# A change to a kernel

A Trainium2 kernel in raw Bass. Each change is traced through the code before it is run; then its result is given, and at the end why.

## The inputs

From the reference program:

~~~python
D_MODEL = 1024
BATCH = 1
SEQ = 256
DEPTH = 2
NORM_EPS = 1e-6
D_FF = 2816
FFN_RES_SCALE = 0.5
A_HEADS = 8
A_HEAD_DIM = 64
A_PATTERNS = ((128, 1), (512, 4), (2048, 16))
A_BLOCK = 128
B_HEADS = 4
B_HEAD_DIM = 128
B_CONV = 4
B_CHUNK = 64
C_D_INNER = 2 * D_MODEL
C_HEAD_DIM = 64
C_HEADS = C_D_INNER // C_HEAD_DIM
C_GROUPS = 4
C_STATE = 128
C_CONV = 4
C_CHUNK = 64
A_WIDTH = A_HEADS * A_HEAD_DIM
B_WIDTH = B_HEADS * B_HEAD_DIM
EVEN_IN = 3 * A_WIDTH + 4 * B_WIDTH + 2 * B_HEADS
C_XBC = C_D_INNER + 2 * C_GROUPS * C_STATE
ODD_IN = C_D_INNER + C_XBC + C_HEADS
N_EVEN = (DEPTH + 1) // 2
N_ODD = DEPTH // 2
CTX_LEN = 256
GRID_W = 64
N_MIXERS = 3
DA_HEADS = 8
DA_HEAD_DIM = 64
DA_V_DIM = 2 * DA_HEAD_DIM
ROPE_F = DA_HEAD_DIM // 4
ROPE_THETA = 10000.0
Q_BLOCK = 128
FN_GROUPS = 8
FN_GROUP_DIM = D_MODEL // FN_GROUPS
HY_ORDER = 2
HY_EMB = 33
HY_BANDS = (HY_EMB - 1) // 2
HY_FILTER_HIDDEN = 64
HY_SIN_FREQ = 1.0
HY_FAST_DECAY = 0.3
HY_SLOW_DECAY = 1.5
TOP_K = 2
def setup_inputs(seed=0):
    out = dict(first_inputs(seed))
    for name, value in second_inputs(seed + 1).items():
        if name != "x":
            out[name + "_2"] = value
    return out
def setup_inputs(seed=0):
    import zlib
    import numpy as np
    out = dict(_drawn_inputs(seed))
    spreads = {}
    factors = {'odd_conv_b': 3.726,
     'ada_b_2': 2.765,
     'norm1_g_2': 8.0,
     'norm2_g_2': 7.253,
     'attn_lq1_2': 64.0,
     'attn_lk1_2': 64.0,
     'attn_lq2_2': 5.387,
     'attn_lk2_2': 4.903,
     'attn_subln_g_2': 8.0,
     'fnet_b_o_2': 59.048,
     'final_g_2': 8.131}
    for name, (base, spread) in spreads.items():
        noise = np.random.default_rng([zlib.crc32(name.encode()), seed]).standard_normal(out[name].shape)
        drawn = base * np.exp(spread * noise) if base else spread * noise
        out[name] = jnp.asarray(drawn.astype(out[name].dtype))
    for name, factor in factors.items():
        out[name] = (out[name] * factor).astype(out[name].dtype)
    return out
~~~

## The kernel

This version passes the check below. Parts that the changes do not touch are left out, as marked.

~~~python
from contextlib import ExitStack
import concourse.bass as bass
from concourse import mybir
F32 = mybir.dt.float32
F32R = mybir.dt.float32r
I32 = mybir.dt.int32
U32 = mybir.dt.uint32
ALU = mybir.AluOpType
ACT = mybir.ActivationFunctionType
AX_X = mybir.AxisListType.X
P = 128
TOKENS = 256
TB = TOKENS // P
DM = 1024
DC = DM // P
BANK = 512
# ... lines 17 to 21 left out
GRAN = SLOT // 2
SPLITS = 4
# ... lines 24 to 37 left out
N_EXPERTS = 8
MOE_SLOTS = 3 * DM * FF2 // (P * SLOT)
MAX_EXTRA = 3
# ... lines 41 to 63 left out
class Count:
# ... lines 65 to 68 left out
    def __call__(self, sem, k=1):
        self.at[sem.name] = self.at.get(sem.name, 0) + k
        return self.last(sem)
# ... lines 72 to 75 left out
    def last(self, sem, back=0):
        v = self.at.get(sem.name, 0) - back
        return v if self.block is None else v + self.block * self.per[sem.name]
# ... lines 79 to 95 left out
    for tb in range(TB):
# ... lines 97 to 103 left out
    for tb in range(TB):
# ... lines 105 to 112 left out
    for tb in range(TB):
# ... lines 114 to 119 left out
def build_block_kernel(nc, t, const, out):
    ctx = ExitStack()
    with ctx:
# ... lines 123 to 127 left out
        w_hi = sb("w_hi", [P, SPLITS, GRAN], F32R)
        w_lo = sb("w_lo", [P, SPLITS, GRAN], F32R)
        act_hi = sb("act_hi", [P, 16, TOKENS], F32R)
        act_lo = sb("act_lo", [P, 16, TOKENS], F32R)
        h = sb("h", [P, TB, DM])
        xn = sb("xn", [P, TB, DM])
        xt = sb("xt", [P, 2 * DM])
        sg = sb("sg", [P, 2 * BANK])
        hp = sb("hp", [P, 2 * BANK])
        wbc = sb("wbc", [P, DM])
# ... lines 138 to 146 left out
        rt = sb("rt", [P, 16])
        rstd = sb("rstd", [P, 16])
        modt = sb("modt", [P, 64])
        eid = sb("eid", [1, 13], I32)
        ssq = sb("ssq", [P, 16])
# ... lines 152 to 159 left out
        ps = ctx.enter_context(nc.psum_tensor("ps", [P, 8, BANK], F32))
# ... lines 161 to 166 left out
        def banks(b, k=1):
            return ps[:, b:b + k, :].rearrange("p b n -> p (b n)")
# ... lines 169 to 173 left out
        gran_used = sem("gran_used")
        dve_link = sem("dve_link")
# ... lines 176 to 191 left out
        br_done = sem("br_done")
        bt_done = sem("bt_done")
        hh_done = sem("hh_done")
        ht_done = sem("ht_done")
        nhi_done = sem("nhi_done")
# ... lines 197 to 199 left out
        act_sum = sem("act_sum")
# ... lines 201 to 318 left out
        def plan_up(w, n0, width, split=True):
# ... lines 320 to 482 left out
        def _(sp):
# ... lines 484 to 488 left out
            def load(s):
                src, chunks, width, _ = slots[s]
# ... lines 491 to 495 left out
            for s in range(n_slots):
                if s in row_loads:
# ... lines 498 to 500 left out
                    sp.dma_start(wbc[:], row.partition_broadcast(P)).then_inc(wbc_in, 16)
# ... lines 502 to 527 left out
            for tb in range(TB):
                sp.wait_ge(fin, n(fin))
                sp.dma_start(out[0, tb * P:(tb + 1) * P, :], xn[:, tb, :]).then_inc(out_done, 16)
            sp.wait_ge(out_done, n(out_done, 32))
        @block.gpsimd
        def _(pool):
            n = Count()
            def modulation(l):
# ... lines 536 to 541 left out
                for j in range(24):
                    n(ada_sum, 4 if l == 0 and j < 8 else 2)
                    if j + 2 < 24:
                        pool.wait_ge(ada_sum, n.last(ada_sum))
                        load(j + 2)
            def link(ins):
                ins.then_inc(rope_link, 1)
                pool.wait_ge(rope_link, n(rope_link))
# ... lines 550 to 596 left out
            link(pool.tensor_scalar(rstd[:, 4:6], ssq[:, 4:6], 1.0 / DM, EPS, ALU.mult, ALU.add))
            pool.tensor_tensor(rstd[:, 4:6], rstd[:, 4:6], w8(47, 1).to_broadcast([P, TB]), ALU.pow).then_inc(da_rstd, 1)
# ... lines 599 to 604 left out
            for i, (x, at) in enumerate(((da_k, 2), (xn, 0))):
# ... lines 606 to 609 left out
            for u in range(TB * DA_HEADS):
                pool.wait_ge(da_oc, u + 1)
                link(pool.tensor_tensor(rstd[:, u:u + 1], ssq[:, u:u + 1], rt[:, u:u + 1], ALU.add))
                pool.tensor_tensor(rstd[:, u:u + 1], rstd[:, u:u + 1], w8(47, 1), ALU.pow).then_inc(da_rstd, 1)
# ... lines 614 to 616 left out
            for k in range(2):
                c = slice(4 * k, 4 * k + 4)
# ... lines 619 to 646 left out
            for k in range(2):
                for tb in range(TB):
                    at = pos_i[:, 2 * k + tb:2 * k + tb + 1]
                    pool.indirect_dma_start(out=every_in, out_offset=bass.IndirectOffsetOnAxis(ap=at, axis=0),
                                            in_=xn[:, tb, :], in_offset=None).then_inc(rows_moved, 16)
# ... lines 652 to 660 left out
            last = pool.value_load(eid[0:1, 12:13], min_val=N_EXPERTS - 1, max_val=N_EXPERTS + MAX_EXTRA - 1)
            pool.wait_ge(rows_back, last * 16)
# ... lines 663 to 687 left out
        def granule(s, j):
            _, chunks, width, _ = slots[s]
            return chunks // 2, width, j * (chunks // 2) * width
        def nw(l, j):
            return colv[:, V_NW + 48 * l + 8 * j:V_NW + 48 * l + 8 * j + 8]
        def grans(width):
            return 4 if width == BANK else 2
        @block.scalar
        def _(act):
            n = Count()
            gp = [0]
            ahead = [0]
            def hi(k):
                for g in range(gp[0] + ahead[0], gp[0] + k):
                    s = g // 2
                    if g % 2 == 0:
                        act.wait_ge(w_landed[s % RING], n.ring(16 * (s // RING + 1)))
                    c, width, o = granule(s, g % 2)
                    if g >= SPLITS:
                        act.wait_ge(gran_used, n.gran(g - SPLITS + 1))
                    act.activation(w_hi[:, g % SPLITS, 0:c * width], w_raw[:, s % RING, o:o + c * width],
                                   ACT.Copy).then_inc(hi_done, 1)
                gp[0] += k
                ahead[0] = 0
            def hi_ahead(k):
                hi(k)
                gp[0] -= k
                ahead[0] = k
            def sqrt_stats(k):
                act.wait_ge(ms_done, n(ms_done))
                act.activation(rt[:, 0:k], ms[:, 0:k], ACT.Sqrt).then_inc(rt_done, 1)
            def sum_squares(src, waits=None):
                for tb in range(TB):
                    if waits:
                        act.wait_ge(*waits[tb])
                    act.activation(xn[:, tb, :], src(tb), ACT.Square, accum_out=ssq[:, tb:tb + 1]).then_inc(sq_done, 1)
                sqrt_stats(TB)
            def split_banks(rounds=1, scale=None):
                for r in range(rounds):
                    for b in range(4):
                        act.wait_ge(tp_done, n(tp_done))
                        c = 8 * r + 2 * b
                        if scale is None:
                            act.activation(act_hi[:, c:c + 2, :], ps[:, 4 + b, :].rearrange("p (c n) -> p c n", c=2),
                                           ACT.Copy).then_inc(ahi_done, 1)
                            continue
                        for i in range(2):
                            ins = act.activation(act_hi[:, c + i, :], ps[:, 4 + b, i * TOKENS:(i + 1) * TOKENS], ACT.Copy,
                                                 scale=scale(c + i))
                        ins.then_inc(ahi_done, 1)
            def h_split(tb, half, col, bank):
                act.wait_ge(ht_done, n(ht_done))
                for i in range(4):
                    c = 4 * half + i
                    ins = act.activation(act_hi[:, c, tb * P:(tb + 1) * P], ps[:, bank + i // 2, (i % 2) * P:(i % 2 + 1) * P], ACT.Copy,
                                         scale=col[:, c:c + 1])
                    if i % 2:
                        ins.then_inc(nhi_done, 1)
            def post_sums(tb):
                if tb == 0:
                    act.wait_ge(br_done, n(br_done))
                else:
                    act.wait_ge(gran_used, tail_end[0])
                act.activation(xn[:, tb, :], banks(2 * tb, 2), ACT.Square, accum_out=ssq[:, tb:tb + 1]).then_inc(act_sum, 1)
                act.wait_ge(act_sum, n(act_sum))
                act.activation(rt[:, tb:tb + 1], ssq[:, tb:tb + 1], ACT.Sqrt, bias=epsc[:, 0:1], scale=1.0 / DM).then_inc(bt_done, 1)
            def pre_sums(after_post=True):
                for tb in range(TB):
                    if after_post:
                        act.wait_ge(hh_done, n(hh_done, 2))
                    ins = act.activation(xn[:, tb, :], h[:, tb, :], ACT.Square, accum_out=ssq[:, 2 + tb:3 + tb])
                ins.then_inc(act_sum, 1)
                act.wait_ge(act_sum, n(act_sum))
                act.activation(rt[:, 2:4], ssq[:, 2:4], ACT.Sqrt, bias=epsc[:, 0:1], scale=1.0 / DM).then_inc(bt_done, 1)
            tail_end = [0]
            def boundary(col, late):
                tail_end[0] = gp[0]
                act.activation(epsc[:, 1:2], epsc[:, 0:1], ACT.Sqrt)
# ... lines 766 to 774 stand in the diff
                act.activation(epsc[:, 1:2], epsc[:, 0:1], ACT.Silu)
            def start(col, late=0):
                act.wait_ge(boot, BOOT)
                act.wait_ge(rows_c, 1)
                hi(2)
                h_split(0, 0, col, 6)
                h_split(0, 1, col, late)
                hi(2)
                h_split(1, 0, col, 6)
                h_split(1, 1, col, 2)
                pre_sums(after_post=False)
                act.activation(epsc[:, 1:2], epsc[:, 0:1], ACT.Silu)
            def y_high(tb, base, bank, scale, shift):
                t = slice(tb * P, (tb + 1) * P)
                act.wait_ge(tp_done, n.last(tp_done) + 1)
                for c in range(4):
                    ins = act.activation(lat_y[:, c, t], ps[:, bank, c * P:(c + 1) * P], ACT.Identity,
                                         scale=modv[:, scale + c:scale + c + 1], bias=modv[:, shift + c:shift + c + 1])
                ins.then_inc(act_link, 1)
                act.wait_ge(act_link, n(act_link))
                act.activation(act_hi[:, base:base + 4, t], lat_y[:, 0:4, t], ACT.Copy).then_inc(ahi_done, 1)
                act.wait_ge(xt_done, n(xt_done))
                act.activation(act_hi[:, base + 4:base + 8, t], lat_y[:, 4:8, t], ACT.Copy).then_inc(ahi_done, 1)
                n(tp_done, 2)
            def to_attention():
                tail_end[0] = gp[0]
# ... lines 801 to 821 left out
            def context(i):
                if i == 1:
                    act.wait_ge(ctx_in, 16)
                    for tb in range(TB):
                        act.activation(xn[:, tb, :], ctx_x[:, tb, :], ACT.Square, accum_out=ssq[:, 4 + tb:5 + tb]).then_inc(sq_done, 1)
                if i == len(steps(FF1)):
                    act.wait_ge(mod_red, CTX_EVICTED)
                    for b in range(4):
                        act.activation(act_hi[:, 2 * b:2 * b + 2, :], ctx_y[:, 2 * b:2 * b + 2, :], ACT.Copy).then_inc(ahi_done, 1)
            def gated(ff, tbs=TB, beside=None, scaled=False, led=False):
                s = steps(ff)
                def hidden(i):
                    c = s[i][1] // P
                    act.wait_ge(hid_t, n(hid_t))
                    src = banks(6, tbs)[:, 0:c * tbs * P].rearrange("p (c n) -> p c n", c=c)
                    base = 8 + 4 * (i % 2)
                    act.activation(act_hi[:, base:base + c, 0:tbs * P], src, ACT.Copy).then_inc(hhi_done, 1)
                for i, (_, width) in enumerate(s):
                    per = grans(width)
# ... lines 841 to 847 left out
                    act.wait_ge(gran_used, n.gran(gp[0] - per))
# ... lines 849 to 852 left out
                    if scaled:
                        for tb in range(tbs):
                            ins = act.activation(sg[:, tb * BANK:tb * BANK + width], ps[:, 4 + tb, 0:width], ACT.Silu,
                                                 scale=rn[:, tb:tb + 1])
                        ins.then_inc(silu_done, 1)
                    else:
                        act.activation(sg[:, 0:tbs * BANK].rearrange("p (b n) -> p b n", b=tbs)[:, :, 0:width],
                                       ps[:, 4:4 + tbs, 0:width], ACT.Silu).then_inc(silu_done, 1)
# ... lines 861 to 867 left out
            def even():
                base = gp[0] - 4
                ends = [4, 8, 12, 14, 18, 22, 26, 30]
                def out(k):
                    j = EV_ORDER[k]
                    act.wait_ge(gran_used, base + ends[k])
# ... lines 874 to 900 left out
                def exps(i):
                    act.wait_ge(at_mx, n(at_mx))
                    for tb, k in ((0, slice(0, P)), (1, slice(P, 3 * P))):
                        ins = act.activation(a_s[:, i % 2, k], a_s[:, i % 2, k], ACT.Exp,
                                             bias=w8(30 + i % 2, 2)[:, tb:tb + 1], accum_out=w8(32 + i % 2, 2)[:, tb:tb + 1])
# ... lines 906 to 922 left out
                def head_squares(bank, at_col, trash):
                    for i in range(B_HEADS):
                        ins = act.activation(trash[:, i, :], ps[:, bank, i * P:(i + 1) * P], ACT.Square,
                                             accum_out=ssq[:, at_col + i:at_col + i + 1])
# ... lines 927 to 960 left out
                act.activation(rt[:, 0:16], ssq[:, 0:16], ACT.Sqrt, bias=epsc[:, 0:1]).then_inc(ev_rt, 1)
# ... lines 962 to 1008 left out
            def odd():
                base = gp[0] - 4
                ends = [4, 8, 10, 14, 18, 22, 26, 30, 34, 38, 42]
                def out(k):
                    j = OD_ORDER[k]
                    act.wait_ge(gran_used, base + ends[k])
# ... lines 1015 to 1057 left out
                def squares(g, T):
                    act.wait_ge(og_yz, 2 * g + T + 1)
                    act.activation(o_xdt[:, T, :], o_z[:, T, g * BANK:(g + 1) * BANK], ACT.Square,
                                   accum_out=ssq[:, 2 * g + T:2 * g + T + 1]).then_inc(act_link, 1)
                    n(act_link)
                def root(k, count):
                    act.wait_ge(act_link, n.last(act_link))
                    act.activation(rt[:, k:k + count], ssq[:, k:k + count], ACT.Sqrt, bias=epsc[:, 0:1],
                                   scale=C_GROUPS / C_INNER).then_inc(og_rt, 1)
                def normed(g, T):
                    act.wait_ge(og_r, min(g, 3) + 1 + (T if g == 3 else 0))
                    y = o_z[:, T, g * BANK:(g + 1) * BANK]
                    act.activation(y, y, ACT.Copy, scale=rstd[:, 2 * g + T:2 * g + T + 1]).then_inc(og_n, 1)
# ... lines 1071 to 1175 left out
            def diff_attention():
                base = gp[0] - 4
                def out(j, dst, bank, tbs, scale=1.0):
                    act.wait_ge(gran_used, base + 4 * (j + 1))
                    act.activation(dst, ps[:, bank:bank + tbs, :], ACT.Copy, scale=scale).then_inc(proj_out, 1)
                def q_copies(i):
                    for b in (2 * i, 2 * i + 1):
                        act.wait_ge(da_turned, TURNED_K + b + 1)
                        act.activation((hp if i else sg)[:, (b % 2) * BANK:(b % 2 + 1) * BANK], ps[:, b, :], ACT.Copy).then_inc(da_qc, 1)
# ... lines 1185 to 1201 left out
                def exps(u):
# ... lines 1203 to 1205 left out
                    for k in range(2):
                        ins = act.activation(xt[:, 1024 * (u % 2) + 512 * k:1024 * (u % 2) + 512 * k + 512],
                                             ps[:, 2 * (u % 2) + k, :], ACT.Exp,
                                             bias=w8(40)[:, 2 * (u % 2) + k:2 * (u % 2) + k + 1],
                                             accum_out=ms[:, 2 * u + k:2 * u + k + 1])
# ... lines 1211 to 1216 left out
                def square(u):
                    act.wait_ge(da_o, u + 1)
                    act.activation(da_sq[:, u, :], ps[:, 6 + u % 2, 0:P], ACT.Square, accum_out=ssq[:, u:u + 1]).then_inc(da_oc, 1)
                def o_high(head):
                    act.wait_ge(da_turned, TURNED_Q + head + 1)
                    act.activation(act_hi[:, head, :], ps[:, 5, 0:TOKENS], ACT.Copy, scale=w8(45, 1)).then_inc(ahi_done, 1)
# ... lines 1223 to 1236 left out
            def half_root(tb, sem, count=1):
                act.wait_ge(sem, n(sem, count))
                act.activation(xn[:, tb, :], h[:, tb, :], ACT.Square, accum_out=ssq[:, tb:tb + 1]).then_inc(act_sum, 1)
                act.wait_ge(act_sum, n(act_sum))
                act.activation(rt[:, tb:tb + 1], ssq[:, tb:tb + 1], ACT.Sqrt, bias=epsc[:, 0:1], scale=1.0 / DM).then_inc(bt_done, 1)
            def fourier():
# ... lines 1243 to 1252 left out
                for b in range(4):
                    act.wait_ge(ft_x, n(ft_x))
                    act.activation(act_hi[:, 2 * b:2 * b + 2, :], ps[:, b, :].rearrange("p (c n) -> p c n", c=2), ACT.Copy).then_inc(ft_c, 1)
                hi(4)
            def experts():
                def gathered():
                    for k in range(2):
                        act.wait_ge(mo_xc, n(mo_xc))
                        act.activation(act_hi[:, 4 * k:4 * k + 4, 0:P], mo_xe[k].rearrange("p (c n) -> p c n", c=4),
# ... lines 1262 to 1265 left out
                act.activation(xt[:, 0:DM], banks(0, 2), ACT.Copy).then_inc(ro_act, 1)
                half_root(1, h_ready)
                act.activation(epsc[:, 1:2], epsc[:, 0:1], ACT.Exp)
                for tb in range(TB):
                    act.wait_ge(ro_dve, 4 if tb else 1)
                    act.activation(xn[:, tb, :], h[:, tb, :], ACT.Copy, scale=rstd[:, tb:tb + 1]).then_inc(ro_act, 1)
# ... lines 1272 to 1274 left out
                act.activation(wbc[:], banks(2, 2), ACT.Copy).then_inc(ro_act, 1)
# ... lines 1276 to 1278 left out
                with act.Fori(0, n_blocks) as b:
                    start_blocks(n, b)
                    before = gp[0]
                    def beside(i):
                        if i == EVICT_AT:
                            act.wait_ge(gran_used, n.gran(before))
                            act.activation(mo_ye, banks(0, 2), ACT.Copy).then_inc(mo_y, 1)
                        if i == FF_STEPS:
                            act.wait_ge(gran_used, n.gran(gp[0] - 8))
# ... lines 1288 to 1318 left out
        def _(dve):
            n = Count()
            gp = [0]
            ahead = [0]
            def link(ins):
                ins.then_inc(dve_link, 1)
                dve.wait_ge(dve_link, n(dve_link))
            layer, credit, at_sum = [None], [0], [0]
            def accumulate(l, i):
# ... lines 1328 to 1339 left out
                else:
                    dve.wait_ge(ada_sum, n.last(ada_sum))
                    dve.scalar_tensor_tensor(dst, w, x, dst, ALU.mult, ALU.add).then_inc(ada_sum, 1)
                n(ada_sum)
            def lo(k):
                for g in range(gp[0] + ahead[0], gp[0] + k):
                    s = g // 2
                    c, width, o = granule(s, g % 2)
                    dve.wait_ge(hi_done, n.gran(g + 1))
                    dve.tensor_tensor(w_lo[:, g % SPLITS, 0:c * width], w_raw[:, s % RING, o:o + c * width],
                                      w_hi[:, g % SPLITS, 0:c * width].bitcast(F32), ALU.subtract).then_inc(lo_done, 1)
                    if layer[0] is not None and at_sum[0] < (48 if layer[0] else 64):
                        credit[0] += SUM_RATE[layer[0]]
                        if credit[0] >= 1:
                            credit[0] -= 1
                            accumulate(layer[0], at_sum[0])
                            at_sum[0] += 1
                gp[0] += k
                ahead[0] = 0
            def lo_ahead(k):
                lo(k)
                gp[0] -= k
                ahead[0] = k
            def inverse_rms(k, scale):
                dve.tensor_scalar(ms[:, 0:k], ssq[:, 0:k], scale, EPS, ALU.mult, ALU.add).then_inc(ms_done, 1)
                dve.wait_ge(rt_done, n(rt_done))
                link(dve.reciprocal(rstd[:, 0:k], rt[:, 0:k]))
            def split_banks(rounds=1, scale=None):
                for r in range(rounds):
                    for b in range(4):
                        dve.wait_ge(ahi_done, n(ahi_done))
                        c = 8 * r + 2 * b
                        if scale is None:
                            dve.tensor_tensor(act_lo[:, c:c + 2, :], ps[:, 4 + b, :].rearrange("p (c n) -> p c n", c=2),
                                              act_hi[:, c:c + 2, :].bitcast(F32), ALU.subtract).then_inc(alo_done, 1)
                            continue
                        for i in range(2):
                            ins = dve.scalar_tensor_tensor(act_lo[:, c + i, :], ps[:, 4 + b, i * TOKENS:(i + 1) * TOKENS], scale(c + i),
                                                           act_hi[:, c + i, :].bitcast(F32), ALU.mult, ALU.subtract)
# ... lines 1379 to 1381 left out
            def xn_half(tb):
                link(half_rstd(tb))
                dve.tensor_scalar(xn[:, tb, :], h[:, tb, :], rstd[:, tb:tb + 1], None, ALU.mult).then_inc(xn_done, 1)
            def y_scaled(tb, bank, scale, shift):
                dve.wait_ge(tp_done, n(tp_done, 2))
                for c in range(4, 8):
                    ins = dve.tensor_scalar(lat_y[:, c, tb * P:(tb + 1) * P], ps[:, bank + 1, (c - 4) * P:(c - 3) * P],
                                            mod(scale)(c), mod(shift)(c), ALU.mult, ALU.add)
                ins.then_inc(xt_done, 1)
            def y_low(tb, base):
                t = slice(tb * P, (tb + 1) * P)
                for k in (0, 4):
                    dve.wait_ge(ahi_done, n(ahi_done))
                    dve.tensor_tensor(act_lo[:, base + k:base + k + 4, t], lat_y[:, k:k + 4, t],
                                      act_hi[:, base + k:base + k + 4, t].bitcast(F32), ALU.subtract).then_inc(alo_done, 1)
                n(alo_done, 2)
            def h_split(tb, half, col, bank):
                for i in range(4):
                    c = 4 * half + i
                    if i % 2 == 0:
                        dve.wait_ge(nhi_done, n(nhi_done))
                    ins = dve.scalar_tensor_tensor(act_lo[:, c, tb * P:(tb + 1) * P], ps[:, bank + i // 2, (i % 2) * P:(i % 2 + 1) * P], col[:, c:c + 1],
                                                   act_hi[:, c, tb * P:(tb + 1) * P].bitcast(F32), ALU.mult, ALU.subtract)
# ... lines 1405 to 1422 stand in the diff
            def boundary(factor, col, late):
                dve.wait_ge(wbc_in, n(wbc_in, 16))
# ... lines 1425 to 1434 stand in the diff
            def start(col, late=0):
                lo(2)
                h_split(0, 0, col, 6)
                h_split(0, 1, col, late)
                lo(2)
                h_split(1, 0, col, 6)
                h_split(1, 1, col, 2)
                next_rstd()
            def gated(ff, tbs=TB, beside=None, scaled=False, sums=None, windows=None, row=False, led=False):
                s = steps(ff)
                def hidden(i):
                    c = s[i][1] // P
                    dve.wait_ge(hhi_done, n(hhi_done))
                    src = banks(6, tbs)[:, 0:c * tbs * P].rearrange("p (c n) -> p c n", c=c)
                    base = 8 + 4 * (i % 2)
                    dve.tensor_tensor(act_lo[:, base:base + c, 0:tbs * P], src,
                                      act_hi[:, base:base + c, 0:tbs * P].bitcast(F32), ALU.subtract).then_inc(hlo_done, 1)
                for i, (_, width) in enumerate(s):
                    per = grans(width)
# ... lines 1454 to 1461 left out
                    up_end = gp[0]
# ... lines 1463 to 1467 left out
                    dve.wait_ge(gran_used, n.gran(up_end))
                    if scaled:
                        for tb in range(tbs):
                            at = slice(tb * BANK, tb * BANK + width)
                            ins = dve.scalar_tensor_tensor(hp[:, at], ps[:, 6 + tb, 0:width], rn[:, tb:tb + 1], sg[:, at], ALU.mult, ALU.mult)
                        ins.then_inc(hid_done, 1)
                    else:
                        view = [x[:, 0:tbs * BANK].rearrange("p (b n) -> p b n", b=tbs)[:, :, 0:width] for x in (hp, sg)]
                        dve.tensor_tensor(view[0], view[1], ps[:, 6:6 + tbs, 0:width], ALU.mult).then_inc(hid_done, 1)
# ... lines 1477 to 1501 left out
                ins.then_inc(mod_red, 1)
                n(mod_red)
            def context(i):
                if i == CONTEXT_AT:
                    dve.wait_ge(da_rstd, 1)
                    for tb in range(TB):
                        dve.tensor_scalar(xn[:, tb, :], ctx_x[:, tb, :], rstd[:, 4 + tb:5 + tb], None, ALU.mult).then_inc(xn_done, 1)
                if i == len(steps(FF1)):
                    for b in range(4):
                        dve.wait_ge(ahi_done, n(ahi_done))
                        dve.tensor_tensor(act_lo[:, 2 * b:2 * b + 2, :], ctx_y[:, 2 * b:2 * b + 2, :],
                                          act_hi[:, 2 * b:2 * b + 2, :].bitcast(F32), ALU.subtract).then_inc(alo_done, 1)
                    n(alo_done, 4)
                    n(sq_done, TB)
            def row_diag(col, dst=sg):
                dve.tensor_tensor(dst[:].rearrange("p (c n) -> p c n", c=DC), bc_mid(ident, DC), bc(col, P),
                                  ALU.mult).then_inc(diag_done, 1)
            def row_taken(bank):
                dve.wait_ge(bc_ready, n(bc_ready))
                dve.tensor_copy(wbc[:], banks(bank, 2)).then_inc(row_read, 1)
                dve.wait_ge(row_read, n(row_read))
            def to_attention(factor):
                dve.wait_ge(wbc_in, n(wbc_in, 16))
# ... lines 1525 to 1530 stand in the diff
                xn_half(1)
                lo(1)
                y_low(0, 8)
                y_scaled(1, 2, MOD_A1, MOD_B1)
                y_low(1, 8)
            def to_dense():
                end = gp[0]
                row_taken(6)
                dve.wait_ge(br_done, BR_ATTN)
                add_half(0, 0).then_inc(h_first, 1)
                lo(1)
                xn_half(0)
                lo(1)
                y_scaled(0, 6, MOD_A2, MOD_B2)
                y_low(0, 0)
                dve.wait_ge(gran_used, end)
                add_half(1, 0).then_inc(h_ready, 1)
                xn_half(1)
                lo(2)
                y_scaled(1, 0, MOD_A2, MOD_B2)
                y_low(1, 0)
            def scaled(dst, src, col):
                return dve.tensor_tensor(dst, src, bc(col, P), ALU.mult)
# ... lines 1554 to 1557 left out
            def even():
# ... lines 1559 to 1576 left out
                def head_out(i):
                    dve.wait_ge(at_pv, n(at_pv))
                    link(dve.reciprocal(w8(34 + i % 2, 2), w8(32 + i % 2, 2)))
                    for tb in range(TB):
                        ins = dve.tensor_scalar(xn[:, tb, i * A_DIM:(i + 1) * A_DIM], ps[:, 7, 384 + tb * A_DIM:384 + (tb + 1) * A_DIM],
# ... lines 1582 to 1587 left out
                def col(i, T):
                    return w8(i)[:, 4 * T:4 * T + 4]
                def rows(T, k):
                    return rstd[:, 8 * T + 4 * k:8 * T + 4 * k + 4]
# ... lines 1592 to 1613 left out
                link(dve.reciprocal(w8(0), w8(0)))
# ... lines 1615 to 1619 left out
                link(dve.reciprocal(rstd[:, 0:16], rt[:, 0:16]))
                q_part = rstd[:, 0:16].rearrange("p (t k) -> p t k", t=TB)[:, :, 0:4]
# ... lines 1622 to 1625 left out
                scaled(d_kb[0], d_kn[0], col(0, 0))
                scaled(d_qn[0], heads(0), rows(0, 0))
                scaled(d_qn[1], heads(1), rows(1, 0)).then_inc(ev_n, 1)
                scaled(d_kb[1], d_kn[1], col(0, 1))
# ... lines 1630 to 1634 left out
                for T in range(TB):
                    dve.tensor_tensor(d_A[T], bc_mid(tri, 4), bc(col(1, T), P), ALU.mult).then_inc(dl_lg, 1)
                scaled(d_vb[0], heads(2), col(0, 0))
                scaled(d_vb[1], heads(3), col(0, 1)).then_inc(ev_v, 1)
                dve.wait_ge(sv_out, n(sv_out))
                dve.wait_ge(ev_n, 1)
                scaled(d_kd, d_kn[0], col(5, 0))
                scaled(d_qd, d_qn[1], col(4, 1)).then_inc(ev_n, 1)
                scaled(d_kbg, d_kb[1], col(4, 1))
# ... lines 1644 to 1676 left out
                for i in range(2):
                    dve.wait_ge(ahi_done, n(ahi_done))
                    dve.tensor_tensor(act_lo[:, 2 * i:2 * i + 2, :], ps[:, 6 + i, :].rearrange("p (c n) -> p c n", c=2),
                                      act_hi[:, 2 * i:2 * i + 2, :].bitcast(F32), ALU.subtract).then_inc(alo_done, 1)
                dve.wait_ge(dl_ws, 1)
                dve.tensor_tensor(d_vn[1], d_U, heads(2), ALU.subtract).then_inc(dl_vn, 1)
                for T in range(TB):
                    dve.wait_ge(ev_rt, 2 + T)
                    r = rstd[:, 4 * T:4 * T + 4]
                    link(dve.reciprocal(r, rt[:, 4 * T:4 * T + 4]))
# ... lines 1687 to 1691 left out
                for T in range(TB):
# ... lines 1693 to 1695 left out
                    dve.tensor_tensor(act_lo[:, 4:8, at], ps[:, 6 + T, :].rearrange("p (c n) -> p c n", c=4),
                                      act_hi[:, 4:8, at].bitcast(F32), ALU.subtract).then_inc(alo_done, 1)
# ... lines 1698 to 1700 left out
            def odd():
# ... lines 1702 to 1718 left out
                def weighted_x(g):
                    cols = slice(g * BANK, (g + 1) * BANK)
# ... lines 1721 to 1723 left out
                    dve.tensor_tensor(eight(o_xdt[:, 1, :]), eight(o_x[:, 1, cols]), bc(of(T_DT, 1, g), C_DIM), ALU.mult).then_inc(og_x, 1)
# ... lines 1725 to 1731 left out
                def skip(g, T):
                    x = o_x[:, T, g * BANK:(g + 1) * BANK]
                    dve.tensor_tensor(eight(x), eight(x), bc(m_dskip[:, 8 * g:8 * g + 8], C_DIM), ALU.mult).then_inc(dve_link, 1)
# ... lines 1735 to 1738 left out
                def gate(g, T):
                    cols = slice(g * BANK, (g + 1) * BANK)
                    x = o_x[:, T, cols]
                    dve.wait_ge(dve_link, n.last(dve_link))
# ... lines 1743 to 1747 left out
                    dve.tensor_tensor(o_z[:, T, cols], o_z[:, T, cols], x, ALU.mult).then_inc(og_yz, 1)
                def inverse_root(k, count):
                    dve.wait_ge(og_rt, n(og_rt))
                    dve.reciprocal(rstd[:, k:k + count], rt[:, k:k + count]).then_inc(og_r, 1)
# ... lines 1752 to 1850 left out
            def mod_columns(l):
                v = V_ADAB + 48 * l
                dve.wait_ge(mod_red, n.last(mod_red))
# ... lines 1854 to 1867 left out
            def add_half(tb, bank, half=None):
                cols = slice(0, DM) if half is None else slice(BANK * half, BANK * half + BANK)
                link(dve.tensor_tensor(xn[:, tb, cols], banks(bank + 2 * tb, 2)[:, cols], wbc[:, cols], ALU.mult))
                return dve.tensor_tensor(h[:, tb, cols], h[:, tb, cols], xn[:, tb, cols], ALU.add)
            def half_rstd(tb):
                dve.wait_ge(bt_done, n(bt_done))
                return dve.reciprocal(rstd[:, tb:tb + 1], rt[:, tb:tb + 1])
            def diff_attention():
# ... lines 1876 to 1918 left out
                dve.wait_ge(gran_used, gp[0])
# ... lines 1920 to 1932 left out
            def fourier():
                end = gp[0]
                def table(tb):
                    link(half_rstd(tb))
                    dve.tensor_scalar(f_w[:, tb, :], f_l[:, tb, :], rstd[:, tb:tb + 1], None, ALU.mult).then_inc(ft_w, 1)
                dve.wait_ge(br_done, BR_DENSE)
# ... lines 1939 to 1945 left out
                dve.wait_ge(gran_used, end)
# ... lines 1947 to 1953 left out
                for k in range(2):
                    dve.wait_ge(ft_c, 4 * k + 4)
                    first = f_z[:, 4 * k:4 * k + 4, 0]
                    dve.tensor_tensor(first, first, f_b16[:, 4 * k:4 * k + 4], ALU.add).then_inc(ft_w, 1)
                for b in range(4):
                    dve.wait_ge(ft_c, 8 + b + 1)
                    dve.tensor_tensor(act_lo[:, 2 * b:2 * b + 2, :], ps[:, b, :].rearrange("p (c n) -> p c n", c=2),
                                      act_hi[:, 2 * b:2 * b + 2, :].bitcast(F32), ALU.subtract).then_inc(ft_lo, 1)
# ... lines 1962 to 1972 left out
            def experts():
                end = gp[0]
                dve.wait_ge(br_done, BR_FNET)
# ... lines 1976 to 1978 left out
                dve.wait_ge(gran_used, end)
# ... lines 1980 to 2006 left out
                def gather_half(k):
                    dve.wait_ge(mo_x, n(mo_x))
                    for c in range(4):
                        cols = slice(c * P, (c + 1) * P)
# ... lines 2011 to 2016 left out
                def gathered_low(k):
                    dve.wait_ge(mo_xh, n(mo_xh))
                    dve.tensor_tensor(act_lo[:, 4 * k:4 * k + 4, 0:P], mo_xe[k].rearrange("p (c n) -> p c n", c=4),
                                      act_hi[:, 4 * k:4 * k + 4, 0:P].bitcast(F32), ALU.subtract).then_inc(mo_xl, 1)
# ... lines 2021 to 2042 left out
                for k in range(2):
                    gather_half(k)
                    dve.wait_ge(mo_xc, n.last(mo_xc) + k + 1)
# ... lines 2046 to 2051 left out
                def fetched_scaled(tb):
                    y = y_first[:, tb, :]
                    dve.wait_ge(mo_link, 2 + 2 * tb)
                    dve.tensor_tensor(y, y, wbc[:], ALU.mult).then_inc(mo_link, 1)
# ... lines 2056 to 2076 left out
                last = dve.value_load(eid[0:1, 12:13], min_val=N_EXPERTS - 1, max_val=N_EXPERTS + MAX_EXTRA - 1)
                first_gran, first_ahead, first_at = gp[0], ahead[0], dict(n.at)
                with dve.Fori(0, last) as b:
# ... lines 2080 to 2083 left out
                gp[0], ahead[0], n.at = first_gran, first_ahead, first_at
                start_blocks(n, last)
# ... lines 2086 to 2090 left out
                for nh in range(2):
                    cols = slice(nh * BANK, (nh + 1) * BANK)
                    dve.tensor_tensor(mo_ye[:, cols], ps[:, nh, :], wbc[:, cols], ALU.mult).then_inc(mo_end_y, 1)
                for nh in range(2):
                    cols = slice(nh * BANK, (nh + 1) * BANK)
                    for tb in range(TB):
                        dve.wait_ge(mo_end_c, n(mo_end_c))
                        ins = dve.tensor_tensor(h[:, tb, cols], h[:, tb, cols], ps[:, LAST_BANK[nh][tb], :], ALU.add)
                        if nh:
                            ins.then_inc(h_ready, 1)
                for tb in range(TB):
                    link(half_rstd(tb))
                    dve.scalar_tensor_tensor(xn[:, tb, :], h[:, tb, :], rstd[:, tb:tb + 1], fin_g, ALU.mult, ALU.mult).then_inc(fin, 1)
# ... lines 2104 to 2136 left out
        def _(pe):
            n = Count()
            gp = [0]
            def three(out_ap, chunk, cols, g, o, width, start, stop):
                hi, lo = act_hi[:, chunk, cols], act_lo[:, chunk, cols]
                whi, wlo = w_hi[:, g % SPLITS, o:o + width], w_lo[:, g % SPLITS, o:o + width]
                pe.matmul(out_ap, hi, whi, start=start, stop=False)
                pe.matmul(out_ap, lo, whi, start=False, stop=False)
                return pe.matmul(out_ap, hi, wlo, start=False, stop=stop)
            def up(k, outs, between=None, ready=None):
                last = sum(granule(g // 2, 0)[0] for g in range(gp[0], gp[0] + k))
                chunk = 0
                for g in range(gp[0], gp[0] + k):
                    c, width, _ = granule(g // 2, g % 2)
                    pe.wait_ge(lo_done, n.gran(g + 1))
                    for i in range(c):
                        if ready is not None and chunk % 4 == 0:
                            pe.wait_ge(ready, n(ready))
                        for base, cols, bank in outs:
                            ins = three(ps[:, bank, 0:width], base + chunk, cols, g, i * width, width,
                                        chunk == 0, chunk == last - 1)
                        chunk += 1
                    ins.then_inc(gran_used, 1)
                    if between:
                        between(g - gp[0])
                gp[0] += k
            def h_transposes(tb, half, bank, first=False):
                if not first:
                    pe.wait_ge(hh_done, n(hh_done))
                for i in range(4):
                    c = 4 * half + i
                    ins = pe.transpose(ps[:, bank + i // 2, (i % 2) * P:(i % 2 + 1) * P], h[:, tb, c * P:(c + 1) * P], ident)
                ins.then_inc(ht_done, 1)
            def lead(bank, first=False):
                for tb in range(TB):
                    for k in range(4):
# ... lines 2173 to 2185 stand in the diff
            def down(chunks, first=False, final=False, tbs=TB, alo=False, bank=0, ready=None):
                for i, chunk in enumerate(chunks):
                    g = gp[0] + i
                    pe.wait_ge(lo_done, n.gran(g + 1))
                    if alo and i % 2 == 0:
                        pe.wait_ge(alo_done, n(alo_done))
                    if ready is not None and i % 2 == 0:
                        pe.wait_ge(ready, n(ready))
                    for tb in range(tbs):
                        for nh in range(2):
                            ins = three(ps[:, bank + 2 * tb + nh, :], chunk, slice(tb * P, tb * P + P), g, nh * BANK, BANK,
                                        first and i == 0, final and i == len(chunks) - 1)
                    ins.then_inc(gran_used, 1)
                gp[0] += len(chunks)
            def tail(chunks, free=None, act_low=None, bank=0, beside=None):
                for tb in range(TB):
                    if act_low:
                        pe.wait_ge(*act_low[tb])
                    for k, chunk in enumerate(chunks):
                        g = gp[0] + k
                        pe.wait_ge(lo_done, g + 1)
                        for nh in range(2):
                            ins = three(ps[:, bank + 2 * tb + nh, :], chunk, slice(tb * P, tb * P + P), g, nh * BANK, BANK, False, k == 3)
                        if tb:
                            ins.then_inc(gran_used, 1)
                        elif k == 3:
                            ins.then_inc(br_done, 1)
# ... lines 2213 to 2216 left out
                gp[0] += 4
            def turn_half(tb, bank):
                pe.wait_ge(xn_done, n(xn_done))
                for c in range(DC):
                    ins = pe.transpose(ps[:, bank + c // 4, (c % 4) * P:(c % 4 + 1) * P], xn[:, tb, c * P:(c + 1) * P], ident)
                    if c % 4 == 3:
                        ins.then_inc(tp_done, 1)
            def to_attention():
                for k in range(4):
                    g = gp[0] + k
                    c, width, _ = granule(g // 2, g % 2)
                    pe.wait_ge(lo_done, g + 1)
                    pe.wait_ge(alo_done, n(alo_done))
                    for i in range(c):
                        for tb in range(TB):
                            three(ps[:, 4 + tb, 0:width], 2 * k + i, slice(tb * P, tb * P + P), g, i * width, width,
# ... lines 2233 to 2239 left out
                gp[0] += 4
            def lead_half(tb, base, bank, beside=None):
                for k in range(4):
                    g = gp[0] + k
                    c, width, _ = granule(g // 2, g % 2)
# ... lines 2245 to 2247 left out
                    for i in range(c):
                        ins = three(ps[:, bank + tb, 0:width], base + 2 * k + i, slice(tb * P, tb * P + P), g, i * width, width,
                                    k == 0 and i == 0, k == 3 and i == 1)
                    if tb:
                        ins.then_inc(gran_used, 1)
                    if beside:
                        beside(k)
            def to_dense():
# ... lines 2256 to 2258 left out
                gp[0] += 4
            def gated(ff, tbs=TB, beside=None, scaled=False, closing=None, sums=None, windows=None, row=False, ready=None, led=False):
                s = steps(ff)
                last = len(s) - 1
                blocks = [slice(tb * P, tb * P + P) for tb in range(tbs)]
                def hidden(i):
                    c = s[i][1] // P
                    pe.wait_ge(hid_done, n(hid_done))
                    for k in range(c):
                        for tb in range(tbs):
                            o = (k * tbs + tb) * P
                            ins = pe.transpose(banks(6, tbs)[:, o:o + P], hp[:, tb * BANK + k * P:tb * BANK + k * P + P], ident)
# ... lines 2271 to 2273 left out
                late = tbs == 1
# ... lines 2275 to 2277 left out
                for i, (_, width) in enumerate(s):
                    per = grans(width)
# ... lines 2280 to 2285 left out
                    if i or not (scaled or led):
                        up(per, [(0, b, 4 + k) for k, b in enumerate(blocks)], first_hidden if late and i == 1 else None,
# ... lines 2288 to 2293 left out
                    if row and i == 0:
                        pe.wait_ge(silu_done, n.last(silu_done) + 1)
# ... lines 2296 to 2298 left out
                    if i < last:
                        if i:
                            down(chunks(i - 1), i == 1, tbs=tbs)
                        if i or not late:
                            hidden(i)
                n(silu_done)
                if windows and last in windows:
                    n(mod_red)
                early = 1 if tbs == TB else 2
                rest = chunks(last - 1) + chunks(last)
                down(rest[0:early], tbs=tbs)
                hidden(last)
# ... lines 2311 to 2319 left out
            def row_broadcast(src=sg, bank=6):
# ... lines 2321 to 2324 left out
            def even():
                blocks = [slice(tb * P, tb * P + P) for tb in range(TB)]
# ... lines 2327 to 2498 left out
            def odd():
# ... lines 2500 to 2553 left out
                def half_down(chunks, tb, skip=0):
                    for k, chunk in enumerate(chunks):
# ... lines 2556 to 2560 left out
                        if tb:
                            ins.then_inc(gran_used, 1)
# ... lines 2563 to 2675 left out
            def turn_sums(l, nb):
# ... lines 2677 to 2679 left out
                pe.wait_ge(silu_done, n.last(silu_done) + 1)
# ... lines 2681 to 2684 left out
            def turn_context(w):
                pe.wait_ge(silu_done, n.last(silu_done) + 1)
# ... lines 2687 to 2946 left out
~~~

## The check

Each version is built for the chip and then run in the instruction-level simulator with its race detector on. The run must end, and the outputs must be finite and agree with the reference within bounds. A version can fail by a data race, a semaphore race, a deadlock, NaN or inf, wrong values, a read of memory that it has not written, or a refusal by the build. The simulator fills memory that was never written with NaN and refuses most reads of bytes that still belong to an earlier tile.

## Change 1, to the kernel above

~~~diff
--- before.py
+++ after.py
@@ -766,9 +766,10 @@
                 post_sums(0)
                 hi(2)
                 h_split(0, 0, col, 6)
+                hi(1)
+                h_split(0, 1, col, late)
                 post_sums(1)
-                h_split(0, 1, col, late)
-                hi(2)
+                hi(1)
                 h_split(1, 0, col, 6)
                 h_split(1, 1, col, 2)
                 pre_sums()
@@ -1405,18 +1406,21 @@
                     if i % 2:
                         ins.then_inc(nlo_done, 1)
             def add_post(tb, factor):
-                dve.wait_ge(bt_done, n(bt_done))
-                link(dve.reciprocal(rstd[:, tb:tb + 1], rt[:, tb:tb + 1]))
+                dve.wait_ge(act_sum, n(act_sum))
                 for k in range(2):
                     cols = slice(k * BANK, (k + 1) * BANK)
-                    dve.scalar_tensor_tensor(xn[:, tb, cols], ps[:, 2 * tb + k, :], rstd[:, tb:tb + 1], wbc[:, cols],
+                    dve.scalar_tensor_tensor(xn[:, tb, cols], ps[:, 2 * tb + k, :], factor, wbc[:, cols],
                                              ALU.mult, ALU.mult).then_inc(dve_link, 1)
-                for k in range(2):
-                    cols = slice(k * BANK, (k + 1) * BANK)
-                    dve.wait_ge(dve_link, n(dve_link))
-                    dve.scalar_tensor_tensor(h[:, tb, cols], xn[:, tb, cols], factor, h[:, tb, cols],
+                    n(dve_link)
+                    if k == 0:
+                        dve.wait_ge(bt_done, n(bt_done))
+                        link(dve.reciprocal(rstd[:, tb:tb + 1], rt[:, tb:tb + 1]))
+                    else:
+                        dve.wait_ge(dve_link, n.last(dve_link))
+                    dve.scalar_tensor_tensor(h[:, tb, cols], xn[:, tb, cols], rstd[:, tb:tb + 1], h[:, tb, cols],
                                              ALU.mult, ALU.add).then_inc(hh_done, 1)
             def next_rstd():
+                n(act_sum)
                 dve.wait_ge(bt_done, n(bt_done))
                 dve.reciprocal(rn[:], rt[:, 2:4]).then_inc(rs_done, 1)
                 dve.wait_ge(rs_done, n(rs_done))
@@ -1425,10 +1429,10 @@
                 add_post(0, factor)
                 lo(1)
                 h_split(0, 0, col, 6)
+                lo(2)
+                h_split(0, 1, col, late)
                 lo(1)
                 add_post(1, factor)
-                h_split(0, 1, col, late)
-                lo(2)
                 h_split(1, 0, col, 6)
                 h_split(1, 1, col, 2)
                 next_rstd()
@@ -1525,6 +1529,7 @@
                 add_post(0, factor)
                 lo(2)
                 xn_half(0)
+                n(act_sum)
                 add_post(1, factor)
                 lo(1)
                 y_scaled(0, 0, MOD_A1, MOD_B1)
@@ -2173,13 +2178,20 @@
                         g = gp[0] + k
                         c, width, _ = granule(g // 2, g % 2)
                         pe.wait_ge(lo_done, g + 1)
+                        pe.wait_ge(nhi_done, n(nhi_done))
+                        out_ap, cols = ps[:, bank + tb, 0:width], slice(tb * P, tb * P + P)
+                        for i in range(c):
+                            high, o = act_hi[:, 2 * k + i, cols], i * width
+                            pe.matmul(out_ap, high, w_hi[:, g % SPLITS, o:o + width], start=k == 0 and i == 0, stop=False)
+                            pe.matmul(out_ap, high, w_lo[:, g % SPLITS, o:o + width], start=False, stop=False)
                         pe.wait_ge(nlo_done, n(nlo_done))
                         for i in range(c):
-                            ins = three(ps[:, bank + tb, 0:width], 2 * k + i, slice(tb * P, tb * P + P), g, i * width, width,
-                                        k == 0 and i == 0, k == 3 and i == 1)
+                            o = i * width
+                            ins = pe.matmul(out_ap, act_lo[:, 2 * k + i, cols], w_hi[:, g % SPLITS, o:o + width], start=False,
+                                            stop=k == 3 and i == 1)
                         if tb:
                             ins.then_inc(gran_used, 1)
-                        if tb == 0 and k == 1:
+                        if tb == 0 and k == (1 if first else 3):
                             h_transposes(1, 0, 6, first)
                             h_transposes(1, 1, 2, first)
                 gp[0] += 4
~~~

### Trace

1. The hunks in order.
- Hunk 1, ScalarE `boundary`: the order becomes `post_sums(0)`, `hi(2)`, `h_split(0,0)`, `hi(1)`, `h_split(0,1,late)`, `post_sums(1)`, `hi(1)`. It touches `w_hi` slots, `gran_used`, `ht_done`, `nhi_done`, `act_sum` and `bt_done`.
- Hunk 2, VectorE `add_post`: it first waits on `act_sum`. `factor` and `rstd` swap places and the reciprocal moves inside k=0. `next_rstd` counts one `act_sum`. It touches `xn`, `h`, banks 2tb and 2tb+1, `dve_link` and `hh_done`.
- Hunk 3, VectorE `boundary`: `lo(1)`, `h_split(0,0)`, `lo(2)`, `h_split(0,1)`, `lo(1)`, `add_post(1)`.
- Hunk 4, VectorE `to_attention`: one `n(act_sum)` after `xn_half(0)`.
- Hunk 5, TensorE `lead`: a new wait on `nhi_done`, the high matmuls before the `nlo_done` wait, the low matmuls after it. The tb=1 transposes move to k=3 unless `first`.

2. Granule counts. Let G be `gp[0]` on entry, so `tail_end[0] = G`. ScalarE splits 2+1+1 = 4 granules and VectorE 1+2+1 = 4, and TensorE does `gp[0] += 4`. The `hi` of granule g waits `gran_used >= g - SPLITS + 1`: G-3, G-2, G-1 and G for g = G..G+3. `tail` increments `gran_used` only under `if tb:`, once per k, and its tb=1 half waits on `lo_done` of older granules. The first three values arrive without the boundary.

3. Arithmetic. Before: `xn = ps*rstd*wbc`, `h = xn*factor + h`. After: `xn = ps*factor*wbc`, `h = xn*rstd + h`. The product is the same up to fp32 rounding. The operands are legal: one PSUM tensor input, `factor` a scalar as before, and `rstd[:, tb:tb + 1]` a pointer scalar. All SBUF operands start at partition 0.

4. Links in `add_post`. With `dve_link` at v: the k=0 multiply raises it to v+1, the reciprocal link waits for v+2, which needs both increments, and the add then reads `xn` and `rstd`. At k=1 the multiply gives v+3 and `n.last(dve_link)` is v+3. Both read-after-write pairs are waited for. `hh_done` still rises twice per call.

5. `act_sum` counts. ScalarE increments once in each of `post_sums`, `pre_sums` and `half_root`. VectorE counts one per `add_post` and one in `next_rstd`. `start` gives 1 and 1; a boundary gives 3 and 3. In `to_attention` the VectorE order is post 0, half root 0, post 1, and hunk 4 counts the half root. The ScalarE `to_attention` body is left out. The matching `bt_done` order (`add_post(0)`, `xn_half(0)`, `add_post(1)`) shows the same sequence. The wait orders ScalarE's Square write of `xn[:, tb, :]` and its read of banks 2tb, 2tb+1 before the VectorE multiply. The Sqrt that may overlap touches only `ssq`, `rt` and `epsc`.

6. A boundary by hand: does a wait cycle form?
- ScalarE `post_sums(0)` after `br_done`; VectorE `add_post(0)` gives `hh_done` +2.
- ScalarE `hi(G)`, `hi(G+1)`; VectorE `lo(G)`.
- TensorE transposes (0,0) into banks 6,7 and (0,1) into `late`, `late`+1. These calls are left out.
- ScalarE `h_split(0,0)` gives `nhi_done` 1,2; VectorE gives `nlo_done` 1,2.
- ScalarE `hi(G+2)`, then `h_split(0,1)` gives `nhi_done` 3,4.
- VectorE `lo(2)` covers G+1 and G+2, then `h_split(0,1)` gives `nlo_done` 3,4.
- VectorE `lo(1)` of G+3 waits `hi_done >= G+4`. ScalarE issues that after `post_sums(1)`, which waits only on `gran_used >= G` and its own `act_sum`.
- VectorE `add_post(1)` follows and gives `hh_done` +2.
- TensorE tb=0: k=0..3 need `lo_done` G+1..G+4 and `nhi_done`, `nlo_done` 1..4. All come before `add_post(1)`, with no dependence on the tb=1 transposes.
- The transposes (1,0), (1,1) wait `hh_done` 3,4; the tb=1 splits follow, giving counts 5..8.
No cycle in the printed order. One question remains: is bank `late` free before `post_sums(1)`? TensorE's transposes wait only on `hh_done`, so no new wait blocks there.

7. Bank `late` against banks 2,3. Could (0,1) overwrite banks that `post_sums(1)` still reads? In the passing order those transposes needed only `hh_done` 2, which precedes `add_post(1)` on VectorE, so `late` cannot be 2 or 3 there without destroying the tail result. With `late=0` the banks are 0,1, whose last read is the k=1 multiply of `add_post(0)`, linked before `hh_done` 2. The call values are left out. ScalarE reading `late` earlier is guarded by its `ht_done` wait.

8. Bank sharing between ScalarE and VectorE. The Trainium skill, "PSUM — Partial Sum Buffer", states that two engines on one bank and quadrant collide, reads included. ScalarE `h_split` reads `bank + i // 2` and increments after i=1 and i=3; VectorE reads each bank after that count. ScalarE `post_sums(1)` on banks 2,3 may overlap VectorE `h_split(0,1)` on `late`, a different pair by step 7.

9. The moved transposes. (1,0) writes banks 6,7; VectorE's reads there finish at `nlo_done` 2, waited at k=1. (1,1) writes banks 2,3 after `hh_done` 4, which follows both multiplies and the `act_sum` wait. With `first`, k=1 keeps its place after `nlo_done` 2. The transposes hit other banks than `bank + tb`, whose tb=0 group has closed at k=3.

10. Matmuls in `lead`. Step k reads `act_hi` chunks 2k, 2k+1. `nhi_done` count 4tb+k+1 is attached to the later of those two activations, exactly the wait VectorE uses for the same pair. TensorE's counter advances 8 per `lead`, ScalarE's 8 per boundary or `start`, and only `h_split` shows an increment. `w_hi` and `w_lo` are covered by `lo_done >= g + 1`. All three products remain, `start` is on the first matmul only, and `stop` and `gran_used` sit on the last; the Trainium skill, "TensorE: Matmul & The Clock Gate", states that matmuls complete in program order. The first write to the output bank no longer waits for `nlo_done` 1. `nhi_done` 1 follows `hh_done` 1, hence VectorE's earlier `gated` reads, and ScalarE's earlier work. For tb=1, `nhi_done` 5 follows `hh_done` 3. VectorE meanwhile reads banks 6,7 or 2,3, which the passing order already overlapped with this bank at later k.

11. `xn` and `pre_sums`. ScalarE writes `xn[:, tb, :]` after `hh_done` +2, on the add that last reads it. `rstd[:, tb]` is rewritten after `bt_done`, later than its previous readers.

12. Weighing. No certain fault appears. The riskiest new access is the VectorE write of `xn[:, tb, cols]` ahead of `bt_done`, closed by `dve.wait_ge(act_sum, n(act_sum))` with counts that agree on the printed paths. The ScalarE `to_attention` and the call order are left out, which leaves some risk of a miscount. The forecast is a pass.

Verdict before the run: it passes the check (chance of passing: 77 in 100).

### Result

The version passed the check. It also gave the right result on a Trainium2 chip.

## Why change 1 passed

A near version failed with a data race:

~~~text
PsumBankConflict: PSUM bank conflict (core 0): Activation READ(ps) and the earlier DVE READ(ps) both use PSUM bank 0, partitions 0-31, and nothing orders them: the earlier instruction is DVE instruction #110 and engine Activation is only synchronized with DVE instructions through #103.
[cut]
~~~

From that version to this one (the hunks that bear on the fault; 3 others are left out):

~~~diff
--- before.py
+++ after.py
@@ -749,5 +749,5 @@
                 else:
                     act.wait_ge(gran_used, tail_end[0])
-                act.activation(sg[:], banks(2 * tb, 2), ACT.Square, accum_out=ssq[:, tb:tb + 1]).then_inc(act_sum, 1)
+                act.activation(xn[:, tb, :], banks(2 * tb, 2), ACT.Square, accum_out=ssq[:, tb:tb + 1]).then_inc(act_sum, 1)
                 act.wait_ge(act_sum, n(act_sum))
                 act.activation(rt[:, tb:tb + 1], ssq[:, tb:tb + 1], ACT.Sqrt, bias=epsc[:, 0:1], scale=1.0 / DM).then_inc(bt_done, 1)
@@ -1405,34 +1406,32 @@
                     if i % 2:
                         ins.then_inc(nlo_done, 1)
-            def add_post(tb, factor, tail_end):
-                if tb == 0:
-                    dve.wait_ge(br_done, n(br_done))
-                else:
-                    dve.wait_ge(gran_used, tail_end)
+            def add_post(tb, factor):
+                dve.wait_ge(act_sum, n(act_sum))
                 for k in range(2):
                     cols = slice(k * BANK, (k + 1) * BANK)
                     dve.scalar_tensor_tensor(xn[:, tb, cols], ps[:, 2 * tb + k, :], factor, wbc[:, cols],
                                              ALU.mult, ALU.mult).then_inc(dve_link, 1)
-                n(dve_link, 2)
-                dve.wait_ge(bt_done, n(bt_done))
-                link(dve.reciprocal(rstd[:, tb:tb + 1], rt[:, tb:tb + 1]))
-                for k in range(2):
-                    cols = slice(k * BANK, (k + 1) * BANK)
+                    n(dve_link)
+                    if k == 0:
+                        dve.wait_ge(bt_done, n(bt_done))
+                        link(dve.reciprocal(rstd[:, tb:tb + 1], rt[:, tb:tb + 1]))
+                    else:
+                        dve.wait_ge(dve_link, n.last(dve_link))
                     dve.scalar_tensor_tensor(h[:, tb, cols], xn[:, tb, cols], rstd[:, tb:tb + 1], h[:, tb, cols],
                                              ALU.mult, ALU.add).then_inc(hh_done, 1)
             def next_rstd():
+                n(act_sum)
                 dve.wait_ge(bt_done, n(bt_done))
                 dve.reciprocal(rn[:], rt[:, 2:4]).then_inc(rs_done, 1)
                 dve.wait_ge(rs_done, n(rs_done))
             def boundary(factor, col, late):
-                tail_end = gp[0]
                 dve.wait_ge(wbc_in, n(wbc_in, 16))
-                add_post(0, factor, tail_end)
+                add_post(0, factor)
                 lo(1)
                 h_split(0, 0, col, 6)
+                lo(2)
+                h_split(0, 1, col, late)
                 lo(1)
-                add_post(1, factor, tail_end)
-                h_split(0, 1, col, late)
-                lo(2)
+                add_post(1, factor)
                 h_split(1, 0, col, 6)
                 h_split(1, 1, col, 2)
~~~

The exposed place is `add_post`, whose k=0 multiply now reads `ps[:, 2 * tb + k, :]` before the `bt_done` wait. ScalarE's `post_sums` reads the same banks through `banks(2 * tb, 2)` in its Square. In the earlier passing kernel the `bt_done` wait stood first and followed that Square. Here `dve.wait_ge(act_sum, n(act_sum))` takes over. `act_sum` is attached to the Square itself, and `n(act_sum)` in `next_rstd` and `to_attention` keeps VectorE's count matched to ScalarE's up to each `add_post`: 3 and 3 per boundary.

The near version had no such wait. Its `add_post` waited on `br_done` or `gran_used`, the same TensorE signals that `post_sums` waits on. Sending the Square's output to `sg` removed the clash on `xn`, but both engines still read bank 0 with nothing between them. The message reports an Activation read and a DVE read of bank 0, partitions 0-31; the pair is likely the tb=0 Square and the k=0 multiply.

The rule is in the message and in the Trainium skill, "PSUM — Partial Sum Buffer": two engines on one bank and quadrant collide, reads against reads included, with an error status and mostly wrong data. The two sources agree. A chip run is reported only for the passing version; none is shown for the near version.

The trace in hindsight. Step 5 decided it: it named the `act_sum` wait as ordering the Square's read of banks 2tb, 2tb+1 before the multiply, and its counts (1 and 1, 3 and 3) recount correctly. Step 12 ranked the `xn` write as the risk; the near run shows the same wait is also needed for the bank reads. Step 5 rested on the left-out ScalarE `to_attention`; steps 6, 7 and 10 rested on the left-out transpose calls, the values of `late` and `bank`, and the call order. The pass settles those counts and banks for this run.

To carry over. When a VectorE read of PSUM is moved ahead of a wait, check whether that wait also kept it apart from a ScalarE read of the same bank. Two readers released by the same TensorE signal are not ordered with each other, and redirecting an SBUF output does not separate them.
